# A change to a kernel

A Trainium2 kernel in raw Bass. Each change is traced through the code before it is run; then its result is given, and at the end why.

## The inputs

From the reference program:

~~~python
D_MODEL = 1024
BATCH = 1
SEQ = 512
DEPTH = 1
N_META = 16
ATT_HEADS = 4
ATT_HEAD_DIM = 64
ATT_V_DIM = 2 * ATT_HEAD_DIM
REC_HEADS = 4
REC_DK = 128
REC_DV = 128
ATT_WIDTH = ATT_HEADS * ATT_V_DIM
REC_WIDTH = REC_HEADS * REC_DV
MIX_WIDTH = ATT_WIDTH + REC_WIDTH
COL_SIZES = (
    ATT_HEADS * 2 * ATT_HEAD_DIM,
    ATT_HEADS * 2 * ATT_HEAD_DIM,
    ATT_WIDTH,
    REC_HEADS * REC_DK,
    REC_HEADS * REC_DK,
    REC_WIDTH,
    REC_WIDTH,
)
IN_COLS = sum(COL_SIZES)
SPLIT_POINTS = tuple(int(v) for v in np.cumsum(COL_SIZES)[:-1])
Q_BLOCK = 128
REC_CHUNK = 64
ROPE_THETA = 10000.0
PEER_HEADS = 8
PEER_QUERY_DIM = 256
N_KEYS = 128
N_EXPERTS = N_KEYS * N_KEYS
PEER_TOPK = 16
PEER_BLOCK = 128
EPS = 1e-6
CHUNK = 64
N_HEADS_SB = 8
HEAD_DIM_SB = 64
D_SB = N_HEADS_SB * HEAD_DIM_SB
N_GROUPS_SGU = 8
GROUP_DIM_SGU = 64
D_SGU = N_GROUPS_SGU * GROUP_DIM_SGU
SGU_CHUNK = 128
IN_WIDTHS = (D_SB, D_SB, D_SB, D_SB, D_SGU, D_SGU, D_SGU, D_MODEL, D_MODEL)
def setup_inputs(seed=0):
    out = dict(first_inputs(seed))
    for name, value in second_inputs(seed + 1).items():
        if name != "x":
            out[name + "_2"] = value
    return out
def setup_inputs(seed=0):
    import zlib
    import numpy as np
    out = dict(_drawn_inputs(seed))
    spreads = {}
    factors = {'rec_norm_w': 9.238,
     'diff_lambda_k2': 5.903,
     'diff_subln_w': 2.716,
     'sgu_ln_g_2': 3.324,
     'sgu_ln_b_2': 3.339,
     'b_spatial_2': 2.982,
     'diff_lambda_q1': 2.971,
     'ffn_norm_w': 3.597}
    for name, (base, spread) in spreads.items():
        noise = np.random.default_rng([zlib.crc32(name.encode()), seed]).standard_normal(out[name].shape)
        drawn = base * np.exp(spread * noise) if base else spread * noise
        out[name] = __import__('jax').numpy.asarray(drawn.astype(out[name].dtype))
    for name, factor in factors.items():
        out[name] = (out[name] * factor).astype(out[name].dtype)
    return out
~~~

## The kernel

This version passes the check below. Parts that the changes do not touch are left out, as marked.

~~~python
import math
from contextlib import ExitStack
import numpy as np
import concourse.bass as bass
from concourse import mybir
ALU = mybir.AluOpType
ACT = mybir.ActivationFunctionType
AXX = mybir.AxisListType.X
F32 = mybir.dt.float32
U32 = mybir.dt.uint32
I32 = mybir.dt.int32
P = 128
D = 1024
KT = D // P
SEQ = 512
NB = SEQ // P
NM = 16
T = NM + SEQ
W = 512
HA, DH = 4, 64
# ... lines 21 to 24 left out
TOP = 16
SLOTS = HP * TOP
TG = 2
TOK = P // TG
BATCH = 2
PER_HEAD = TOP // BATCH
PER_BLOCK = HP * PER_HEAD
RING = 8
LEAD = 2
HEADS = NB * HP
GATHERS = HEADS * TOP
H2, DH2 = 8, 64
NG, GC = 8, 64
EPS = 1e-6
NEG = -1e30
FMIN = -3.4028234663852886e38
LAM0 = 0.2
# ... lines 42 to 47 stand in the diff
GROUP_OF = {b: g for g in PRE for b in g}
POST_OF = {b: g for g in POST for b in g}
KEYS = [0, 1, (2, 3)]
KEYS_OF = {0: 0, 1: 1, 2: (2, 3), 3: (2, 3)}
# ... lines 52 to 58 stand in the diff
    n = heads_per_unit(b)
    return [2 * (n * u % (H2 // 2) + m) + n * u // (H2 // 2) for m in range(n)]
def units2(g):
    return [(b, u) for b in g for u in range(H2 // heads_per_unit(b))]
def tiles(name, g, *more):
    return [(name, g, *more, i) for i in range(4)]
# ... lines 65 to 67 left out
    rows, used = [], 0
    for r, row in enumerate(chain):
        want = max(used, round(len(fill) * (r + 1) / len(chain)))
        if any(use(s)[0] for s in row):
# ... lines 72 to 78 left out
    rows = [[] for _ in range(n)]
# ... lines 80 to 91 left out
    rows = [[("n0", g[0])], [("norm1", g[0])] + [("n0", b) for b in g[1:]]] + [[("norm1", b)] for b in g[1:]]
# ... lines 93 to 107 left out
    units = [(b, hh) for b in g for hh in range(HA)]
# ... lines 109 to 112 left out
        last, every = 2 * (HA * (k + 1) - 1) + 3, 1 if b == g[-1] else 2
# ... lines 114 to 124 left out
    rows = [[("n0", b)], [("norm1", b)], rf, [("fs", g)], rq[0:2], [("lam",)], rq[2:4], [("f", b)], [("fq", g)]]
# ... lines 126 to 135 left out
    first, second = key_steps(0, 0)[0:3], key_steps(0, 0)[3:6]
# ... lines 137 to 150 left out
def second_rows(g):
    n = 2 // len(g)
    rows = shared(tiles("q2", g) + tiles("k2", g), 7 // n)
# ... lines 154 to 158 left out
    gate = pairs_of(tiles("za", g), n)
# ... lines 160 to 164 left out
    for r, row in enumerate(att):
# ... lines 166 to 179 left out
    wo = tiles("wo", g, 0) + tiles("wo", g, 1)
# ... lines 181 to 184 left out
    wo = shared(wo, 6)
    for i, name in enumerate(("n1", "m1", "n2")):
        wo[2 + i] = wo[2 + i] + [(name, b)]
# ... lines 188 to 212 stand in the diff
    name, g, i = s[0], s[1], s[-1]
    nb = len(g) if isinstance(g, tuple) else 1
# ... lines 215 to 223 left out
    if name in ("ua", "ud"):
        return 0, (nb if i == 1 else 0), 1
    b = g
# ... lines 227 to 234 stand in the diff
    if len(s) == 1:
        return 0
# ... lines 237 to 254 left out
    for i, (row, w) in enumerate(zip(rows, work)):
# ... lines 256 to 266 left out
        elif s[0] in ("us", "ue"):
            self.scores = s[0] == "us"
        elif s[0] in ("zs", "zd"):
            self.rows = s[0] == "zs"
        elif s[0] in ("out", "wo", "ua", "ud"):
# ... lines 272 to 274 left out
    for row in ticks:
# ... lines 276 to 283 left out
    chosen, last = [[] for _ in ticks], 0
# ... lines 285 to 304 left out
def make_plan():
    first = [("consts",)] + flat(opening_rows()) + opening_keys()
# ... lines 307 to 313 left out
    rows = input_rows(3) + [[], []]
    for i, row in enumerate(normal_rows2(1)):
# ... lines 316 to 321 left out
    for k in range(n):
        b = k // PER_BLOCK
        out += [("dots", k), ("gelu", k)]
        if k % PER_BLOCK == 0 and b:
            out.append(("take", b - 1))
        g = k // PER_HEAD + LEAD
# ... lines 328 to 334 stand in the diff
def ends():
    a, b, w, a_at, b_at, freed, loads = 0, 0, 0, {}, {}, [], []
    for s in PLAN:
        ua, ub, ut = use(s)
# ... lines 339 to 341 left out
        if ut:
# ... lines 343 to 345 left out
            elif ub:
                freed.append(("b", b))
            else:
                w += 1
# ... lines 350 to 355 stand in the diff
        if s[0] in ("n0", "xn", "n1", "n2"):
            free[s] = last
        elif s[0] == "n3" or s[0] == "norm1" and s[1] == GROUP_OF[s[1]][0]:
# ... lines 359 to 363 left out
class Arena:
    def __init__(self, tensor, at, end):
        self.tensor, self.at, self.end = tensor, at, end
    def take(self, n):
        ap = self.tensor[:, self.at:self.at + n]
        self.at += n
        assert self.at <= self.end, (self.at, self.end)
        return ap
def cut(ap, *dims):
    names = "abcd"[:len(dims)]
    return ap.rearrange(f"p ({' '.join(names)}) -> p {' '.join(names)}", **dict(zip(names, dims)))
def build(nc, t, out):
    ctx = ExitStack()
    with ctx:
        def sb(name, words, dt=F32):
            return ctx.enter_context(nc.sbuf_tensor(name, [P, words], dt))
        def sem(name):
            return ctx.enter_context(nc.semaphore(name))
        psum_a = [ctx.enter_context(nc.psum_tensor(f"pa{i}", [P, 512], F32)) for i in range(RA)]
        psum_b = [ctx.enter_context(nc.psum_tensor(f"pb{i}", [P, 512], F32)) for i in range(RB)]
        psum_y = [ctx.enter_context(nc.psum_tensor(f"py{i}", [P, 512], F32)) for i in range(2)]
        ident = sb("ident", P)[:, :]
        tri = sb("tri", P)[:, :]
        stri = sb("stri", P)[:, :]
        h1 = cut(sb("h1", NB * D)[:, :], NB, D)
        an = sb("an", D)[:, :]
        wbuf = cut(sb("wbuf", NW * TILE)[:, :], NW, TILE)
        ring = sb("uv_rows", RING * 2 * D)
        uv_rows = cut(ring[:, :], RING, 2 * D)
        xrep = cut(sb("xrep", 2 * TG * D)[:, :], 2, TG, D)
        sc = cut(sb("sc", 2 * W)[:, :], 2, W)
        xnT = cut(sb("xnT", KT * P)[:, :], KT, P)
# ... lines 396 to 402 stand in the diff
        ffnwT = small.take(KT)
        sublnw = small.take(1)
# ... lines 405 to 409 left out
        lbt = cut(small.take(3 * HR), 3, HR)
        neg_lam = small.take(1)
# ... lines 412 to 418 stand in the diff
        gst = cut(small.take(3 * NG), 3, NG)
        mx = cut(small.take(4), 2, 2)
# ... lines 421 to 428 left out
        iota = small.take(TOP)
        token_mask = small.take(TOK)
# ... lines 431 to 436 stand in the diff
        sv = cut(tk.take(2 * TOP), 2, TOP)
# ... lines 438 to 454 left out
        S = p1.take(W)
# ... lines 456 to 493 left out
        k2T = cut(p3.take(4 * SEQ), 4, SEQ)
        v2 = cut(p3.take(NB * W), NB, W)
# ... lines 496 to 498 left out
        hT_words = p3.take(KT * P * GM2)
        q2_words = p3.take(4 * P * GM2)
        vb = cut(p3.take(W * GM2), GM2, W)
        o2_za_words = p3.take(2 * W * GM2)
        o2, za = cut(o2_za_words[:, 0:W * GM2], GM2, W), cut(o2_za_words[:, W * GM2:], GM2, W)
        zone2 = p3.take(9 * W)
        zs = cut(zone2[:, 0:2 * W], 2, W)
# ... lines 506 to 510 left out
        ub = cut(zone2[:, 0:W * GM2], GM2, W)
        zb = cut(zone2[:, 2 * W:2 * W + W * GM2], GM2, W)
        yT_words = zone2[:, 0:KT * P * GM2]
        merged = cut(zone2[:, 4 * W:4 * W + D * GM2], GM2, D)
        up_t = zone2[:, 8 * W:9 * W]
        norm_w = zone2[:, 0:D]
        xn2T = cut(o2_za_words, KT, 2 * P)
        qp2 = cut(zone2[:, 6 * W:8 * W], 4, 2 * P)
# ... lines 519 to 534 stand in the diff
        act_s, dve_s = sem("act_s"), sem("dve_s")
        rows_done = sem("rows_done")
        lam_sums, lam_exps = sem("lam_sums"), sem("lam_exps")
        f_sig, f_raw, g_done = sem("f_sig"), sem("f_raw"), sem("g_done")
        d_done, ex_done, x_ready = sem("d_done"), sem("ex_done"), sem("x_ready")
        kd_ready = sem("kd_ready")
        mx_done, wt_ready = sem("mx_done"), sem("wt_ready")
        sums_done, roots_done, mixrows = sem("sums_done"), sem("roots_done"), sem("mixrows")
        xr_done, xn_done, xr_ready = sem("xr_done"), sem("xn_done"), sem("xr_ready")
        idx_ready, gmax, gexp = sem("idx_ready"), sem("gmax"), sem("gexp")
        uv_free = sem("uv_free")
        uv_full = [sem(f"uv_full{i}") for i in range(RING)]
        dots_ready, hid_ready, mix_ready = sem("dots_ready"), sem("hid_ready"), sem("mix_ready")
        y_free = sem("y_free")
        r1_done, h1_done = sem("r1_done"), sem("h1_done")
        l_ready, w_ready = sem("l_ready"), sem("w_ready")
# ... lines 551 to 556 stand in the diff
                  ("rotm", rotm), ("tri", tri),
                  ("sublnw", sublnw), ("iota", iota), ("token_mask", token_mask), ("stri", stri),
# ... lines 559 to 563 left out
        def index(b):
            return b - GROUP_OF[b][0]
# ... lines 566 to 568 left out
        def index2(b):
            return b - POST_OF[b][0]
# ... lines 571 to 578 left out
        def before(g):
            n = PRE.index(g)
# ... lines 581 to 586 stand in the diff
            return SLOTS * (b + 1)
        def norm_weights(b, last):
            if last:
                return fw, ld_f, 16
            if b == NB - 1:
                return uv_rows[:, (GATHERS - RING) % RING, 0:D], ld_l, 16
            return (norm_w, ld_n, 16) if b == NB - 2 else (norm_w, ld_p, 16 * POST_CONSTS)
        @block.sync
        def _(sp):
# ... lines 596 to 612 stand in the diff
                    free = 0 if index(b) else ROW_BUFFER_FREE[("n0", b)]
                    sp.wait_ge(b_full, max(B_AT[("a3", before(GROUP_OF[b])[-1])], free))
                    if not index(b):
                        sp.wait_ge(xr_done, b)
                sp.dma_start(normal(b), t["x"][P * b:P * (b + 1), :]).then_inc(ld_x[index(b)], 16)
# ... lines 618 to 634 left out
            for s in PLAN:
# ... lines 636 to 646 left out
                elif s[0] == "ldpost":
# ... lines 648 to 651 left out
                    sp.dma_start(norm_w, t["finw1"].broadcast_to([P, D])).then_inc(ld_p, 16)
# ... lines 653 to 657 left out
                    load_last_norm()
                elif s[0] == "store":
# ... lines 660 to 665 stand in the diff
                    for name, dst in CONSTS:
                        sp.dma_start(dst, t[name]).then_inc(ld_c, 16)
                    load_angles((0,))
                elif s == ("rq", (0,), 3):
# ... lines 670 to 676 stand in the diff
            open_banks = []
            def a_bank():
                n = na[0]
                if n >= RA:
                    pe.wait_ge(a_free, n - RA + 1)
                na[0] += 1
                return psum_a[n % RA]
            def b_bank():
                n = nb[0]
                if n >= RB:
                    pe.wait_ge(b_free, n - RB + 1)
                nb[0] += 1
# ... lines 689 to 697 stand in the diff
                w = cut(tile(), KT, P)
                ps = a_bank()
                for k in range(KT):
                    last = mm(ps[:, 0:n], w[:, k, :], src[:, k, 0:n], k == 0, k == KT - 1)
                last.then_inc(a_full, 1)
            def rows_tile(src, g, i, n_tiles, bank, full, meta=False, k0=0):
# ... lines 704 to 715 left out
                        last.then_inc(full, 1)
                if i < n_tiles - 1:
# ... lines 718 to 723 stand in the diff
                    for k in range(4):
                        last = nc.tensor.transpose(ps[:, P * k:P * (k + 1)], src[:, P * (4 * h + k):P * (4 * h + k + 1)], ident)
                    last.then_inc(full, 1)
# ... lines 727 to 791 left out
            def rotate(src, width):
                per = W // width
                for i in range(0, HA, per):
                    mm(b_bank()[:, :], rotm, src[:, i:i + per, :], True, True).then_inc(b_full, 1)
            def scores(b, hh):
                j = index(b)
                q = cut(qT_words[:, 0:HA * P * len(GROUP_OF[b])], HA, P * len(GROUP_OF[b]))
# ... lines 799 to 808 stand in the diff
            def turned_weights(b, hh):
                n = HA * b + hh
# ... lines 811 to 845 left out
            def weighted_rows(k):
                b = k // PER_BLOCK
                first, final = k % PER_BLOCK == 0, (k + 1) % PER_BLOCK == 0
# ... lines 849 to 863 left out
            def stick_scores(b, u):
# ... lines 865 to 867 left out
                if u == 0 and b == g[0]:
                    pe.wait_ge(a_free, A_AT[("k2", g, 3)])
                ps = b_bank()
                for m, hh in enumerate(unit_heads(b, u)):
                    r = slice(DH2 * (hh % 2), DH2 * (hh % 2 + 1))
                    mm(ps[:, nk * m:nk * (m + 1)], q[r, hh // 2, P * index2(b):P * (index2(b) + 1)], k2T[r, hh // 2, 0:nk],
# ... lines 874 to 879 stand in the diff
                for c in range(heads_per_unit(b) * (b + 1)):
                    last = nc.tensor.transpose(ps[:, P * c:P * (c + 1)], ae[:, n % 2, P * c:P * (c + 1)], ident)
                last.then_inc(a_full, 1)
# ... lines 883 to 889 stand in the diff
                                  v2[:, i, DH2 * hh:DH2 * (hh + 1)], i == 0, i == b)
                last.then_inc(a_full, 1)
# ... lines 892 to 898 left out
            def gated_half(b, src):
# ... lines 900 to 902 left out
                last.then_inc(a_full, 1)
            def gated_rows(b):
                pe.wait_ge(y_ready, b + 1)
                for src in (o2, vb):
                    ps = a_bank()
                    for k in range(4):
# ... lines 909 to 914 stand in the diff
                    weighted_rows(s[1])
                    continue
# ... lines 917 to 970 left out
                elif name in COLS_2:
                    g, i = s[1:]
                    if name == "q2" and i == 0:
                        pe.wait_ge(b_free, B_AT[("n3", g[-1])])
# ... lines 975 to 981 stand in the diff
                elif name in ("ua", "ud"):
                    g, c, i = s[1:]
                    if c == 0 and i == 0:
                        pe.wait_ge(a_free, A_AT[("yt" if not is_last(g) else "yo" if name == "ua" else "yb", g[-1])])
                    src = yT_last if is_last(g) else yT_words[:, 0:KT * P * len(g)]
# ... lines 987 to 1000 left out
                elif name == "yb":
                    pe.wait_ge(b_free, B_AT[("sg", s[1])])
                    gated_half(s[1], vb)
                elif name == "yo":
                    pe.wait_ge(y_ready, s[1] + 1)
# ... lines 1006 to 1013 stand in the diff
                        pe.wait_ge(a_free, A_AT[("mt", g[-1])])
                    rows_tile(cut(hT_words[:, 0:KT * P * len(g)], KT, P * len(g)), g, i, 4, b_bank, b_full)
# ... lines 1016 to 1018 left out
        def _(act):
            na, own, mixed, sticks = [0], [0], [0], [0]
            table = [None]
            def tables(func):
                if TABLES[func] != table[0]:
                    nc.scalar.preload_act_table_set(TABLES[func])
                    table[0] = TABLES[func]
            def fn(dst, src, func, **more):
                if func in TABLES:
                    tables(func)
                return nc.scalar.activation(dst, src, func, **more)
            def bank():
                act.wait_ge(a_full, na[0] + 1)
                na[0] += 1
                return psum_a[(na[0] - 1) % RA]
            def step(ins):
                own[0] += 1
                ins.then_inc(act_s, 1)
# ... lines 1037 to 1042 stand in the diff
                return fn(rs[r, col:col + 1], rs[r, col:col + 1], ACT.Exp, scale=-0.5)
            def normal_rows(b):
                tables(ACT.Exp)
                act.wait_ge(ld_x[index(b)], 16 * sum(index(c) == index(b) for c in range(b + 1)))
# ... lines 1047 to 1052 left out
            def take_cols(name, g, i):
# ... lines 1054 to 1058 left out
                if name in ("rf", "rq"):
                    dst = (rec_k if name == "rf" else rec_q)[:, 0:len(g), P * i:P * (i + 1)]
                    src = cut(ps[:, 0:n], len(g), P)
                elif name == "ak":
                    dst, src = kT[:, i, NM + P * g[0]:NM + P * g[0] + n], ps[:, 0:n]
                else:
                    dst, src = cut(qT_words[:, 0:HA * n], HA, n)[:, i, :], ps[:, 0:n]
# ... lines 1066 to 1134 left out
            def hidden(k):
                tables(ACT.Gelu)
                act.wait_ge(dots_ready, k + 1)
                part = dots[:, BATCH * (k % 8):BATCH * (k % 8 + 1)]
                fn(part, part, ACT.Gelu).then_inc(hid_ready, 1)
            def stick_logs(b, u):
                tables(ACT.Exp)
                n = sticks[0]
                sticks[0] += 1
                g = POST_OF[b]
# ... lines 1145 to 1152 stand in the diff
                fn(e, e, ACT.Ln, bias=1.0).then_inc(l_ready, 1)
# ... lines 1154 to 1168 stand in the diff
                        if is_last(g):
                            dst = {"ub": ub_last, "zb": zb_last, "ga": ga_last[:, c, :], "gb": gb_last[:, c, :]}.get(name, dst)
                    func = {"v2": ACT.Copy, "vb": ACT.Gelu_apprx_tanh, "ub": ACT.Gelu_apprx_tanh, "za": ACT.Silu,
# ... lines 1172 to 1178 stand in the diff
            for s in PLAN:
                name = s[0]
# ... lines 1181 to 1281 left out
                elif name in ROWS_2 and s[2] == 3:
                    if s[0] == "v2" and s[1] != POST[0]:
                        act.wait_ge(idx_ready, SCORES_READ[("v2", s[1])])
                    take_rows2(s[0], s[1])
                elif name == "ln":
                    tables(ACT.Exp)
# ... lines 1288 to 1295 stand in the diff
                elif name == "zt":
                    wide = heads_per_unit(s[1]) * P * (s[1] + 1)
# ... lines 1298 to 1304 left out
                elif name in ("yt", "mt"):
                    b = s[1]
                    dst = columns(yT_words if name == "yt" else hT_words, POST_OF[b])
# ... lines 1308 to 1320 left out
        def _(dve):
            n_b, own, mixed, sticks = [0], [0], [0], [0]
            V = nc.vector
            def bank():
                dve.wait_ge(b_full, n_b[0] + 1)
                n_b[0] += 1
                return psum_b[(n_b[0] - 1) % RB]
# ... lines 1328 to 1330 left out
            def step(ins):
                own[0] += 1
                ins.then_inc(dve_s, 1)
                dve.wait_ge(dve_s, own[0])
            def columns(words, g):
                return cut(words[:, 0:KT * P * len(g)], KT, P * len(g))
# ... lines 1337 to 1360 left out
            def weighted_columns(dst, n, weights):
                for h in range(2):
                    emptied(V.tensor_tensor(dst[:, 4 * h:4 * h + 4, :], cut(bank()[:, :], 4, P)[:, :, 0:n],
                                            weights[:, 4 * h:4 * h + 4].unsqueeze(2).broadcast_to([P, 4, n]), ALU.mult))
# ... lines 1365 to 1590 left out
            def mix_weights(k):
                dve.wait_ge(hid_ready, k + 1)
                if k >= 2:
                    dve.wait_ge(uv_free, BATCH * (k - 1))
                at, col = BATCH * (k % 8), BATCH * k % (2 * SLOTS)
                step(V.tensor_tensor(wcol[:, k % 2, :], dots[:, at:at + BATCH], gate[:, col:col + BATCH], ALU.mult))
                V.tensor_tensor(mix_w[k % 2], token_mask.unsqueeze(1).broadcast_to([P, BATCH, TOK]),
                                wcol[:, k % 2, :].unsqueeze(2).broadcast_to([P, BATCH, TOK]), ALU.mult).then_inc(mix_ready, 1)
            def take_sums(b):
                dve.wait_ge(uv_free, gather_y(b))
# ... lines 1601 to 1606 stand in the diff
                g, j = POST_OF[b], index2(b)
                if b == 0:
                    dve.wait_ge(ld_p, 16 * POST_CONSTS)
                    step(V.memset(wsT[GC:P, :, 0:GC], 0.0))
                dve.wait_ge(a_free, A_AT[("vb", g, 3)])
# ... lines 1612 to 1618 left out
            def scaled_columns(b):
                j = index2(b)
                vc, _ = norm_buffers(POST_OF[b])
# ... lines 1622 to 1663 left out
            for s in PLAN:
# ... lines 1665 to 1669 left out
                elif name == "tk":
                    top_part(HP * s[1] + s[2], s[3])
# ... lines 1672 to 1677 stand in the diff
                elif name == "lam":
                    lambdas()
# ... lines 1680 to 1726 left out
                elif name == "m1":
                    b = s[1]
                    dve.wait_ge(r1_done, b + 1)
                    weights, loaded, count = norm_weights(b, 0)
# ... lines 1731 to 1744 left out
                elif name == "ya":
                    b = s[1]
                    dve.wait_ge(a_free, A_AT[("zv", b, H2 // heads_per_unit(b) - 1)])
                    V.tensor_tensor(o2[:, index2(b), :], o2[:, index2(b), :], za[:, index2(b), :], ALU.mult).then_inc(y_ready, 1)
                elif name in ("ua", "ud") and s[3] == 1:
# ... lines 1750 to 1755 stand in the diff
                    weights, loaded, count = norm_weights(b, 1)
                    dve.wait_ge(loaded, count)
                    V.scalar_tensor_tensor(h1[:, b, :], h1[:, b, :], rs[:, 17 + b:18 + b], weights, ALU.mult, ALU.mult)\
                        .then_inc(fin_ready, 1)
        @block.gpsimd
        def _(pool):
# ... lines 1762 to 1769 left out
def tile_index(s):
    at = 0
    for name, count in TILE_NAMES:
        if name == s[0]:
            return at + (s[2] if len(TILE_DIMS[name]) == 1 else s[2] * TILE_DIMS[name][1] + s[3])
        at += count
    raise KeyError(s)
# ... lines 1777 to 1785 left out
    for name, _ in TILE_NAMES:
        if name in COLS_IN:
            out += by_cols(w_in, W * COLS_IN[name])
        elif name in ROWS_IN:
            out += by_rows(w_in, W * ROWS_IN[name])
        elif name in COLS_2:
            out += by_cols(w_in_2, W * COLS_2[name])
        elif name in ROWS_2:
# ... lines 1794 to 1810 left out
    half = DH // 2
    for part in range(2):
# ... lines 1813 to 1839 left out
        "wt": weight_tiles(i["w_in"][0], i["w_out"][0], i["peer_w_query"][0], i["w_in_2"][0], i["w_up_a_2"][0],
                           i["w_up_b_2"][0], i["w_out_2"][0]),
# ... lines 1842 to 1863 left out
~~~

## The check

Each version is built for the chip and then run in the instruction-level simulator with its race detector on. The run must end, and the outputs must be finite and agree with the reference within bounds. A version can fail by a data race, a semaphore race, a deadlock, NaN or inf, wrong values, a read of memory that it has not written, or a refusal by the build. The simulator fills memory that was never written with NaN and refuses most reads of bytes that still belong to an earlier tile.

## Change 1, to the kernel above

~~~diff
--- before.py
+++ after.py
@@ -42,6 +42,7 @@
 AREA = 16896
 RA = RB = 3
 NW = 4
+XW = 7
 TILE = KT * P
 PRE = [(0,), (1,), (2, 3)]
 POST = [(0, 1), (2,), (3,)]
@@ -52,7 +53,7 @@
 COLS_IN = {"rf": 4, "rq": 3, "ak": 1, "aq": 0}
 ROWS_IN = {"av": 2, "ri": 5, "rg": 6}
 COLS_2 = {"q2": 0, "k2": 1}
-ROWS_2 = {"v2": 2, "za": 3, "ub": 4, "vb": 5, "zb": 6}
+ROWS_2 = {"q2r": 0, "k2r": 1, "v2": 2, "za": 3, "ub": 4, "vb": 5, "zb": 6}
 def heads_per_unit(b):
     return max(1, 4 // (b + 1)) if b != 2 else 1
 def unit_heads(b, u):
@@ -188,25 +189,26 @@
     return rows + wo + [[("fin", k) for k in g], [("fd", g[0])], [("fd", k) for k in g[1:]] + [("store", k) for k in g] + [("n3", b)]]
 def last_rows(b):
     g = (b,)
-    rows = [[("n1", b), ("m1", b), ("n2", b), ("n3", b)], tiles("q2", g) + tiles("k2", g)]
-    fill = [tiles(name, g) for name in ("v2", "vb", "ub", "zb", "za")]
+    rows = [[("hu", b)], tiles("q2r", g), tiles("k2r", g), [("qt", b)], tiles("v2", g), [("kt", b)]]
+    fill = [tiles(name, g) for name in ("vb", "ub", "zb", "za")]
     fill += [tiles(name, g, c) for name in ("gb", "ga") for c in range(2)]
-    fill += [[("ud", g, c, i) for i in range(2)] for c in range(2)]
-    between = {2: ("ln", b), 3: ("l2", b), 4: ("sg", b), 5: ("yb", b)}
-    units = units2(g)
-    for n in range(len(units) + 3):
+    fill += [[("ud", g, 0, i) for i in range(2)], [("ud", g, 1, 0)], [("ud", g, 1, 1)]]
+    between = {0: ("hx", b), 2: ("ln", b), 3: ("l2", b), 4: ("sg", b), 5: ("yb", b)}
+    n_units = H2
+    for n in range(n_units + 3):
         row = {4: [("fin", b - 1)], 5: [("fd", b - 1), ("store", b - 1)]}.get(n, [])
         for lag, names in ((3, ("zv",)), (2, ("zt",)), (1, ("zd", "ze"))):
-            if 0 <= n - lag < len(units):
-                row += [(name, *units[n - lag]) for name in names]
+            if 0 <= n - lag < n_units:
+                row += [(name, b, n - lag) for name in names]
         if n in between:
             row.append(between[n])
-        if n < len(units):
-            row.append(("zs", *units[n]))
+        if n < n_units:
+            row += [("zp", b, n // 2)] * (n % 2 == 0) + [("zl", b, n)]
         rows.append(row + fill[n])
     rows += [[("ya", b)], [("yo", b)]] + [[("ua", g, c, i) for i in range(2)] for c in range(2)]
-    rows += [[("mt", b)], tiles("wo", g, 0), tiles("wo", g, 1), [("fin", b), ("fd", b), ("store", b)]]
-    return rows
+    for h in range(2):
+        rows += [[("mh", b, h)]] + [[("wo", g, c, 2 * h + i) for i in range(2)] for c in range(2)]
+    return rows + [[("fl", b)]]
 def use(s):
     if len(s) == 1:
         return 0, 0, 0
@@ -227,8 +229,9 @@
     return {"norm1": (0, 2 + 2 * meta, 0), "rotk": (0, nb + meta, 0), "rotq": (0, nb, 0), "lm": (0, 2, 0),
             "kdt": (1 + meta, 0, 0), "st": (1, meta + (b != NB - 1), 0), "r3": (0, 1, 0), "a3": (0, 1, 0),
             "us": (3 if b == NB - 1 else 2, 0, 0), "ut": (2 if b == NB - 1 else 1, 0, 0), "uv": (1, 0, 0),
-            "xt": (0, 2, 0), "s1": (1, 0, 1), "n3": (0, 2, 0), "zs": (0, 1, 0), "zt": (1, 0, 0), "zv": (1, 0, 0),
-            "sg": (0, 1, 0), "yt": (2, 0, 0), "yb": (1, 0, 0), "yo": (1, 0, 0), "mt": (2, 0, 0)}.get(name, (0, 0, 0))
+            "xt": (0, 2, 0), "s1": (1, 0, 1), "n3": (0, 2, 0), "zs": (0, 1, 0), "zp": (0, 2, 0), "zt": (1, 0, 0), "zv": (1, 0, 0),
+            "sg": (0, 1, 0), "yt": (2, 0, 0), "yb": (1, 0, 0), "yo": (1, 0, 0), "mt": (2, 0, 0), "mh": (1, 0, 0),
+            "hu": (0, 2, 0), "qt": (1, 0, 0), "kt": (1, 0, 0)}.get(name, (0, 0, 0))
 def flat(rows):
     return [s for row in rows for s in row]
 def tensor_work(s):
@@ -328,7 +331,7 @@
         if g < HEADS and k % PER_HEAD < 6:
             out.append(("tk", g // HP, g % HP, k % PER_HEAD))
         out += [("mix", k), *ticks[k], ("rows", k)]
-    return first + out + [("ldlast",)] + [("take", NB - 1)] + flat(last_rows(NB - 1))
+    return first + out + [("ldlast",)] + flat(last_rows(NB - 1))
 PLAN = make_plan()
 SUMS_AT = {(s[0][0], s[1]): n + 1 for n, s in enumerate(s for s in PLAN if s[0] in ("r1", "a1"))}
 MIXED_AT = {(s[0][0], s[1]): n + 1 for n, s in enumerate(s for s in PLAN if s[0] in ("r2", "a2"))}
@@ -350,6 +353,21 @@
                 freed.append(("w", w))
     return a_at, b_at, loads, freed
 A_AT, B_AT, LOADS, FREED = ends()
+TAIL = LOADS.index(("q2r", POST[-1], 0))
+def places():
+    spots, nth, before, last, count = [], [], [], {}, {}
+    for n in range(len(LOADS)):
+        j = (n - TAIL) % (NW + XW) if n >= TAIL else 0
+        spot = j if j >= NW else (TAIL + j if n >= TAIL else n) % NW
+        spots.append(spot)
+        before.append(last.get(spot))
+        count[spot] = count.get(spot, 0) + 1
+        nth.append(count[spot])
+        last[spot] = n
+    return spots, nth, before
+SPOTS, NTH, SPOT_BEFORE = places()
+def stick_bank(b, u):
+    return B_AT[("zp", b, u // 2)] - 1 + u % 2 if b == NB - 1 else B_AT[("zs", b, u)]
 def row_buffer():
     free, last = {}, 0
     for s in PLAN:
@@ -396,7 +414,7 @@
         qp = cut(sb("qp", 4 * P)[:, :], 4, P)
         fw = sb("fw", D)[:, :]
         tk = Arena(sb("tk", 992 + 2 * BATCH * TOK), 0, 992 + 2 * BATCH * TOK)
-        small = Arena(sb("small", 1176), 0, 1176)
+        small = Arena(sb("small", 1193), 0, 1193)
         area = sb("area", AREA)
         normw = small.take(KT)
         normg2 = small.take(KT)
@@ -412,7 +430,7 @@
         lamt = small.take(4)
         eps = small.take(1)
         log08 = small.take(1)
-        ss = small.take(21)
+        ss = small.take(22)
         rs = small.take(21)
         hss = cut(small.take(2 * NB * HR), 2, NB, HR)
         hrs = cut(small.take(2 * NB * HR), 2, NB, HR)
@@ -431,6 +449,11 @@
         dots = small.take(8 * BATCH)
         expert_ids = small.take(2 * SLOTS).bitcast(I32)
         gate = small.take(2 * SLOTS)
+        last_ss = small.take(4)
+        last_tot = small.take(2)
+        last_ln, last_half, last_r1, last_r1s, last_ln2, last_s, last_s8 = (small.take(1) for _ in range(7))
+        last_v0 = small.take(1)
+        neg_ln_d = small.take(1)
         tk_words = tk.take(2 * NK + TOP * TOP)
         rows2 = cut(tk_words[:, 0:2 * NK], 2, NK)
         cand = tk_words[:, 2 * NK:]
@@ -519,16 +542,18 @@
         sc3 = [k2T[:, :, 2 * P:3 * P], cut(v2[:, 2, :], 4, P), k2T[:, :, 3 * P:], cut(v2[:, 3, :], 4, P)]
         sga = cut(q2_words, GM2, W)
         sgb = za
-        p4 = Arena(ring, 2 * D, RING * 2 * D)
+        wmore = cut(ring[:, D:D + XW * TILE], XW, TILE)
+        p4 = Arena(ring, D + XW * TILE, RING * 2 * D)
         ub_last, zb_last, vc_last, vq_last, up_last = (p4.take(W) for _ in range(5))
         ga_last, gb_last = cut(p4.take(2 * W), 2, W), cut(p4.take(2 * W), 2, W)
         yT_last, merged_last = p4.take(KT * P), p4.take(D)
+        q_rows, k_rows = p4.take(W), p4.take(W)
         consts = sem("consts")
         meta_sums, meta_roots, meta_rows = sem("meta_sums"), sem("meta_roots"), sem("meta_rows")
         ld_x, ld_m, ld_c, ld_h = [sem("ld_x0"), sem("ld_x1")], sem("ld_m"), sem("ld_c"), sem("ld_h")
         ld_i, ld_k, ld_w = sem("ld_i"), sem("ld_k"), sem("ld_w")
         ld_f, ld_n, ld_p, ld_a, ld_l = sem("ld_f"), sem("ld_n"), sem("ld_p"), sem("ld_a"), sem("ld_l")
-        w_full = [sem(f"w_full{i}") for i in range(NW)]
+        w_full = [sem(f"w_full{i}") for i in range(NW + XW)]
         w_done = sem("w_done")
         a_full, a_free = sem("a_full"), sem("a_free")
         b_full, b_free = sem("b_full"), sem("b_free")
@@ -551,6 +576,8 @@
         ln_r, ln_rt, ln_v = sem("ln_r"), sem("ln_rt"), sem("ln_v")
         y_ready = sem("y_ready")
         rf_done, fin_ready, stored = sem("rf_done"), sem("fin_ready"), sem("stored")
+        u_ready, sq_done, ss_ready, scales = sem("u_ready"), sem("sq_done"), sem("ss_ready"), sem("scales")
+        half_ready, hw_ready = sem("half_ready"), sem("hw_ready")
         block = ctx.enter_context(nc.Block())
         FIRST = (("ident", ident), ("normw", normw))
         CONSTS = (("lblog", lblog), ("lam_in", lam_in), ("recw", recw),
@@ -581,6 +608,8 @@
             return PRE[n - 1] if n else None
         def is_last(g):
             return g == POST[-1]
+        def place(n):
+            return wbuf[:, SPOTS[n], :] if SPOTS[n] < NW else wmore[:, SPOTS[n] - NW, :]
         def key_inputs(b):
             return xn2T[:, :, P * (b - 2):P * (b - 1)] if b >= 2 else xnT
         def gather_y(b):
@@ -596,17 +625,21 @@
             n = 0
             def load_tile():
                 nonlocal n
-                if n >= NW:
-                    kind, count = FREED[n - NW]
+                if SPOT_BEFORE[n] is not None:
+                    kind, count = FREED[SPOT_BEFORE[n]]
                     sp.wait_ge({"a": a_full, "b": b_full, "w": w_done}[kind], count)
+                elif SPOTS[n] >= NW:
+                    sp.wait_ge(uv_free, GATHERS - RING + 2 * BATCH)
+                if n == TAIL:
+                    sp.wait_ge(uv_full[RING - 1], 16 * (GATHERS // RING))
                 s = LOADS[n]
                 if s[0] == "sc":
-                    src, slot = t["skT"][s[2]], wbuf[:, n % NW, 0:W]
+                    src, slot = t["skT"][s[2]], place(n)[:, 0:W]
                 elif s[0] == "s1":
-                    src, slot = t["skT"][s[2]][:, 2 * P * s[3]:2 * P * (s[3] + 1)], wbuf[:, n % NW, 0:2 * P]
+                    src, slot = t["skT"][s[2]][:, 2 * P * s[3]:2 * P * (s[3] + 1)], place(n)[:, 0:2 * P]
                 else:
-                    src, slot = t["wt"][tile_index(s)], wbuf[:, n % NW, :]
-                sp.dma_start(slot, src).then_inc(w_full[n % NW], 16)
+                    src, slot = t["wt"][tile_index(s)], place(n)
+                sp.dma_start(slot, src).then_inc(w_full[SPOTS[n]], 16)
                 n += 1
             def load_x(b):
                 if b:
@@ -660,6 +693,11 @@
                     b = s[1]
                     sp.wait_ge(fin_ready, b + 1)
                     sp.dma_start(out[P * b:P * (b + 1), :], h1[:, b, :]).then_inc(stored, 16)
+                elif s[0] == "fl":
+                    for c in (1, 0):
+                        half = slice(W * c, W * (c + 1))
+                        sp.wait_ge(*((fin_ready, NB) if c else (half_ready, 1)))
+                        sp.dma_start(out[P * s[1]:P * (s[1] + 1), half], h1[:, s[1], half]).then_inc(stored, 16)
                 if use(s)[2]:
                     load_tile()
                 if s == ("rf", (0,), 3):
@@ -670,7 +708,7 @@
                     sp.dma_start(masks.bitcast(I32), t["masks"]).then_inc(ld_k, 16)
                 elif s == ("av", (0,), 3):
                     sp.dma_start(fw, t["ffnw"].broadcast_to([P, D])).then_inc(ld_w, 16)
-            sp.wait_ge(stored, 16 * NB)
+            sp.wait_ge(stored, 16 * (NB + 1))
         @block.tensor
         def _(pe):
             na, nb, nw, rows = [0], [0], [0], [0]
@@ -689,9 +727,9 @@
                 return psum_b[n % RB]
             def tile():
                 n = nw[0]
-                pe.wait_ge(w_full[n % NW], 16 * (n // NW + 1))
+                pe.wait_ge(w_full[SPOTS[n]], 16 * NTH[n])
                 nw[0] += 1
-                return wbuf[:, n % NW, :]
+                return place(n)
             def mm(o, l, r, start, stop):
                 return nc.tensor.matmul(o, l, r, start=start, stop=stop, skip_group_check=True)
             def cols_tile(src, n):
@@ -718,6 +756,21 @@
                     last.then_inc(w_done, 1)
                 else:
                     open_banks.clear()
+            def halves_tile(src, c, i, halves):
+                w = cut(tile(), 2, W)
+                if i == 0:
+                    halves[c] = b_bank()
+                    open_banks.append(c)
+                for k in range(2):
+                    last = mm(halves[c][:, :], src[:, 2 * i + k, :], w[:, k, :], i + k == 0, i == 3 and k == 1)
+                last.then_inc(*((b_full, 1) if i == 3 else (w_done, 1)))
+                if i == 3:
+                    open_banks.remove(c)
+            def quarter_transposes(src):
+                ps = a_bank()
+                for k in range(4):
+                    last = nc.tensor.transpose(ps[:, P * k:P * (k + 1)], src[:, P * k:P * (k + 1)], ident)
+                last.then_inc(a_full, 1)
             def transposes(src, bank, full):
                 for h in range(2):
                     ps = bank()
@@ -799,10 +852,11 @@
                 pe.wait_ge(b_free, B_AT[("rotq", GROUP_OF[b])])
                 end = NM + P * (b + 1)
                 lo = NM if b == NB - 1 else 0
-                for part in range(2):
+                parts = [a_bank(), a_bank()]
+                for part, ps in enumerate(parts):
                     rows_ = slice(DH * part, DH * (part + 1))
-                    ps = a_bank()
                     mm(ps[:, 0:end - lo], q[rows_, hh, P * j:P * (j + 1)], kT[rows_, hh, lo:end], True, False)
+                for ps in parts:
                     mm(ps[:, end - lo - P:end - lo], ident, tri, False, True).then_inc(a_full, 1)
                 if lo:
                     mm(a_bank()[:, 0:2 * NM], q[:, hh, P * j:P * (j + 1)], k_meta[:, hh, :, :], True, True).then_inc(a_full, 1)
@@ -874,6 +928,16 @@
                        True, False)
                     last = mm(ps[:, nk * (m + 1) - P:nk * (m + 1)], ident, stri, False, True)
                 last.then_inc(b_full, 1)
+            def paired_scores(b, pair):
+                q = cut(q2_words[:, 0:4 * P], 4, P)
+                if pair == 0:
+                    pe.wait_ge(a_free, A_AT[("kt", b)])
+                banks = [b_bank(), b_bank()]
+                for part, ps in enumerate(banks):
+                    r = slice(DH2 * part, DH2 * (part + 1))
+                    mm(ps[:, :], q[r, pair, :], k2T[r, pair, :], True, False)
+                for ps in banks:
+                    mm(ps[:, W - P:], ident, stri, False, True).then_inc(b_full, 1)
             def turned_sticks(b, u, n):
                 pe.wait_ge(w_ready, n + 1)
                 ps = a_bank()
@@ -883,7 +947,7 @@
             def stick_values(b, u, n):
                 pe.wait_ge(a_free, A_AT[("zt", b, u)])
                 ps = a_bank()
-                for m, hh in enumerate(unit_heads(b, u)):
+                for m, hh in enumerate([u] if b == NB - 1 else unit_heads(b, u)):
                     for i in range(b + 1):
                         c = (b + 1) * m + i
                         last = mm(ps[:, DH2 * m:DH2 * (m + 1)], w2T[:, n % 2, P * c:P * (c + 1)],
@@ -909,6 +973,7 @@
                         last = nc.tensor.transpose(ps[:, P * k:P * (k + 1)], src[:, index2(b), P * k:P * (k + 1)], ident)
                     last.then_inc(a_full, 1)
             transposed, sticks = 0, 0
+            halves = {}
             for s in PLAN:
                 name = s[0]
                 if name == "rows":
@@ -975,7 +1040,21 @@
                     cols_tile(cut(hT_words[:, 0:KT * P * len(g)], KT, P * len(g)), P * len(g))
                 elif name in ROWS_2:
                     g, i = s[1:]
+                    if name == "q2r" and i % 2 == 0:
+                        pe.wait_ge(b_free, B_AT[("hu", g[-1])] - 1 + i // 2)
                     rows_tile(cut(hT_words[:, 0:KT * P * len(g)], KT, P * len(g)), g, i, 4, a_bank, a_full)
+                elif name == "hu":
+                    for h in range(2):
+                        pe.wait_ge(u_ready, h + 1)
+                        ps = b_bank()
+                        for k in range(4):
+                            last = nc.tensor.transpose(ps[:, P * k:P * (k + 1)], an[:, P * (4 * h + k):P * (4 * h + k + 1)], ident)
+                        last.then_inc(b_full, 1)
+                elif name in ("qt", "kt"):
+                    pe.wait_ge(a_free, A_AT[("q2r" if name == "qt" else "k2r", POST[-1], 3)])
+                    quarter_transposes(q_rows if name == "qt" else k_rows)
+                elif name == "zp":
+                    paired_scores(*s[1:])
                 elif name in ("ga", "gb"):
                     g, c, i = s[1:]
                     rows_tile(cut(hT_words[:, 0:KT * P * len(g)], KT, P * len(g)), g, i, 4, a_bank, a_full)
@@ -1006,8 +1085,17 @@
                     gated_half(s[1], o2)
                 elif name == "mt":
                     g = POST_OF[s[1]]
-                    pe.wait_ge(b_free, B_AT[("ua" if is_last(g) else "ud", g, 1, 1)])
-                    transposes(merged_last if is_last(g) else merged[:, index2(s[1]), :], a_bank, a_full)
+                    pe.wait_ge(b_free, B_AT[("ud", g, 1, 1)])
+                    transposes(merged[:, index2(s[1]), :], a_bank, a_full)
+                elif name == "mh":
+                    b, h = s[1:]
+                    pe.wait_ge(b_free, B_AT[("ua", POST_OF[b], h, 1)])
+                    quarter_transposes(merged_last[:, W * h:W * (h + 1)])
+                elif name == "wo" and is_last(s[1]):
+                    g, c, i = s[1:]
+                    if c == 0 and i % 2 == 0:
+                        pe.wait_ge(a_free, A_AT[("mh", g[-1], i // 2)])
+                    halves_tile(cut(hT_words[:, 0:KT * P], KT, P), c, i, halves)
                 elif name == "wo":
                     g, c, i = s[1:]
                     if c == 0 and i == 0:
@@ -1037,6 +1125,39 @@
                 act.wait_ge(act_s, own[0])
             def empty(dst, src, func=ACT.Copy, scale=1.0):
                 fn(dst, src, func, scale=scale).then_inc(a_free, 1)
+            def last_scales(b):
+                act.wait_ge(uv_free, gather_y(b))
+                for c in range(2):
+                    fn(yT_last[:, W * c:W * (c + 1)], psum_y[c][:, :], ACT.Square, accum_out=last_ss[:, 2 * c:2 * c + 1])
+                for c in range(2):
+                    act.wait_ge(u_ready, c + 1)
+                    last = fn(merged_last[:, W * c:W * (c + 1)], an[:, W * c:W * (c + 1)], ACT.Square,
+                              accum_out=last_ss[:, 2 * c + 1:2 * c + 2])
+                last.then_inc(sq_done, 1)
+                act.wait_ge(ss_ready, 1)
+                step(fn(last_ln, last_tot[:, 0:1], ACT.Ln, scale=1.0 / D, bias=eps))
+                fn(last_half, last_ln, ACT.Copy, scale=-0.5)
+                fn(last_r1, last_ln, ACT.Exp, scale=-0.5)
+                step(fn(last_r1s, last_ln, ACT.Exp, scale=-1.0, bias=neg_ln_d))
+                step(fn(last_ln2, last_tot[:, 1:2], ACT.Ln, scale=last_r1s, bias=eps))
+                step(fn(last_s, last_ln2, ACT.Exp, scale=-0.5, bias=last_half))
+                fn(last_s8, last_s, ACT.Copy, scale=DH2 ** -0.5).then_inc(scales, 1)
+                act.wait_ge(scales, 1)
+            def last_store(b):
+                tables(ACT.Exp)
+                for c in range(2):
+                    act.wait_ge(b_free, B_AT[("wo", POST_OF[b], c, 3)])
+                    last = fn(yT_last[:, W * c:W * (c + 1)], h1[:, b, W * c:W * (c + 1)], ACT.Square,
+                              accum_out=ss[:, 17 + b + c:18 + b + c])
+                    if c == 0:
+                        last.then_inc(sq_done, 1)
+                step(last)
+                act.wait_ge(ss_ready, 2)
+                step(fn(last_ln, ss[:, 18 + b:19 + b], ACT.Ln, scale=1.0 / D, bias=last_v0))
+                fn(rs[:, 17 + b:18 + b], last_ln, ACT.Exp, scale=-0.5).then_inc(rf_done, 1)
+                act.wait_ge(rf_done, b + 1)
+                act.wait_ge(hw_ready, 1)
+                fn(h1[:, b, 0:W], an[:, 0:W], ACT.Copy, scale=rs[:, 17 + b:18 + b]).then_inc(half_ready, 1)
             def root_mean(src, scratch, col, r=slice(0, P)):
                 step(fn(scratch, src, ACT.Square, accum_out=ss[r, col:col + 1]))
                 step(fn(rs[r, col:col + 1], ss[r, col:col + 1], ACT.Ln, scale=1.0 / D, bias=eps[r]))
@@ -1145,8 +1266,8 @@
                 wide = heads_per_unit(b) * P * (b + 1)
                 if u == 0 and b == g[0] and not is_last(g):
                     act.wait_ge(b_free, B_AT[("sg", g[-1])])
-                act.wait_ge(b_full, B_AT[("zs", b, u)])
-                ps = psum_b[(B_AT[("zs", b, u)] - 1) % RB]
+                act.wait_ge(b_full, stick_bank(b, u))
+                ps = psum_b[(stick_bank(b, u) - 1) % RB]
                 e = ae[:, n % 2, 0:wide]
                 step(fn(e, ps[:, 0:wide], ACT.Abs))
                 step(fn(e, e, ACT.Exp, scale=-1.0))
@@ -1154,15 +1275,18 @@
             def stick_exps(b, u, n):
                 tables(ACT.Exp)
                 wide = heads_per_unit(b) * P * (b + 1)
-                act.wait_ge(b_free, B_AT[("zs", b, u)])
+                act.wait_ge(b_free, stick_bank(b, u))
                 fn(ae[:, n % 2, 0:wide], zs[:, n % 2, 0:wide], ACT.Exp).then_inc(w_ready, 1)
             def take_stick_values(b, u):
                 nh = heads_per_unit(b)
-                first = unit_heads(b, u)[0]
+                first = u if b == NB - 1 else unit_heads(b, u)[0]
                 heads = cut(o2[:, index2(b), :], H2 // 2, 2, DH2)[:, first // 2:first // 2 + nh, first % 2, :]
                 empty(heads, cut(bank()[:, 0:DH2 * nh], nh, DH2))
             def take_rows2(name, g, c=0):
                 for j, b in enumerate(g):
+                    if name in ("q2r", "k2r"):
+                        empty(q_rows if name == "q2r" else k_rows, bank()[:, :], scale=last_s8 if name == "q2r" else last_s)
+                        continue
                     dst = {"v2": v2[:, b, :]}.get(name)
                     if dst is None:
                         dst = {"vb": vb, "ub": ub, "zb": zb, "za": za, "ga": sga, "gb": sgb}[name][:, j, :]
@@ -1172,7 +1296,7 @@
                             "zb": ACT.Silu, "ga": ACT.Sigmoid, "gb": ACT.Sigmoid}[name]
                     if func in TABLES:
                         tables(func)
-                    empty(dst, bank()[:, :], func)
+                    empty(dst, bank()[:, :], func, scale=last_s if is_last(g) else 1.0)
             def columns(words, g):
                 return cut(words[:, 0:KT * P * len(g)], KT, P * len(g))
             weighed, turned = 0, 0
@@ -1288,8 +1412,19 @@
                     act.wait_ge(ln_r, s[1] + 1)
                     step(fn(gst[:, 2, :], gst[:, 1, :], ACT.Ln, scale=1.0 / GC, bias=eps))
                     fn(gst[:, 2, :], gst[:, 2, :], ACT.Exp, scale=-0.5).then_inc(ln_rt, 1)
-                elif name == "zs":
+                elif name in ("zs", "zl"):
                     stick_logs(*s[1:])
+                elif name == "hu":
+                    tables(ACT.Exp)
+                    last_scales(s[1])
+                elif name == "qt":
+                    empty(q2_words[:, 0:4 * P], bank()[:, :])
+                elif name == "kt":
+                    empty(k2T[:, :, P * s[1]:], cut(bank()[:, :], 4, P))
+                elif name == "mh":
+                    empty(columns(hT_words, POST[-1])[:, 4 * s[2]:4 * s[2] + 4, :], cut(bank()[:, :], 4, P))
+                elif name == "fl":
+                    last_store(s[1])
                 elif name == "ze":
                     stick_exps(s[1], s[2], weighed)
                     weighed += 1
@@ -1601,6 +1736,31 @@
                 for c in range(2):
                     last = V.tensor_copy(h1[:, b, W * c:W * (c + 1)], psum_y[c][:, :])
                 last.then_inc(y_free, 1)
+            def last_rows_up(b):
+                dve.wait_ge(uv_free, gather_y(b))
+                weights, loaded, count = norm_weights(b, 0)
+                dve.wait_ge(loaded, count)
+                dve.wait_ge(b_full, B_AT[("n3", b - 1)])
+                for c in range(2):
+                    V.tensor_tensor(an[:, W * c:W * (c + 1)], psum_y[c][:, :], weights[:, W * c:W * (c + 1)], ALU.mult)\
+                        .then_inc(u_ready, 1)
+                weighted_columns(columns(hT_words, POST_OF[b]), P, normg2)
+                dve.wait_ge(sq_done, 1)
+                V.tensor_tensor(last_tot, last_ss[:, 0:2], last_ss[:, 2:4], ALU.add).then_inc(ss_ready, 1)
+            def last_input(b):
+                dve.wait_ge(scales, 1)
+                step(V.tensor_scalar(h1[:, b, :], an, last_r1, None, ALU.mult))
+            def last_products(b, c):
+                half = slice(W * c, W * (c + 1))
+                if c == 0:
+                    dve.wait_ge(ld_f, 16)
+                V.tensor_tensor(an[:, half], h1[:, b, half], fw[:, half], ALU.mult).then_inc(hw_ready, 1)
+                if c == 0:
+                    dve.wait_ge(sq_done, 2)
+                    V.tensor_scalar(last_v0, ss[:, 17 + b:18 + b], 1.0 / D, EPS, ALU.mult, ALU.add).then_inc(ss_ready, 1)
+            def last_scaled(b):
+                dve.wait_ge(rf_done, b + 1)
+                V.tensor_scalar(h1[:, b, W:], an[:, W:], rs[:, 17 + b:18 + b], None, ALU.mult).then_inc(fin_ready, 1)
             def norm_buffers(g):
                 return (vc_last, vq_last) if is_last(g) else (zone2[:, 4 * W:5 * W], zone2[:, 5 * W:6 * W])
             def layer_norm(b):
@@ -1672,6 +1832,7 @@
                 elif name == "consts":
                     V.memset(ss, 0.0)
                     V.memset(eps, EPS)
+                    V.memset(neg_ln_d, -float(np.log(D)))
                     V.memset(log08, float(np.log(1.0 - LAM0))).then_inc(consts, 1)
                 elif name == "n0" and s[1] == 0:
                     normal_meta()
@@ -1750,6 +1911,14 @@
                     gated(s)
                 elif name == "wo" and s[3] == 3:
                     add_rows(s, lambda b: h1[:, b, :])
+                    if is_last(s[1]):
+                        last_products(s[1][-1], s[2])
+                elif name == "hu":
+                    last_rows_up(s[1])
+                elif name == "hx":
+                    last_input(s[1])
+                elif name == "fl":
+                    last_scaled(s[1])
                 elif name == "fd":
                     b = s[1]
                     dve.wait_ge(rf_done, b + 1)
~~~

### Trace

1. Hunks in diff order.
 - Constants: `XW = 7`; `ROWS_2` gains `q2r`, `k2r`.
 - `last_rows`: new steps `hu`, `qt`, `kt`, `hx`, `zp`, `zl`, `mh`, `fl`; `take`, `n1`, `m1`, `n2`, `n3` go for block 3. `use` gives bank counts.
 - `places`, `SPOTS`, `NTH`, `SPOT_BEFORE`, `stick_bank`: weight slots and b banks.
 - Space: `small` 1193, `ss` 22, new `last_*` words; `wmore` and a shifted `p4` over the ring.
 - Semaphores: 11 `w_full`, plus `u_ready`, `sq_done`, `ss_ready`, `scales`, `half_ready`, `hw_ready`.
 - SP: new slot waits, split final store, `stored` at 16*(NB+1).
 - PE: `place`, `halves_tile`, `quarter_transposes`, reordered `scores`, `paired_scores`, `hu`, `mh`.
 - ACT: `last_scales`, `last_store`, scaled `empty`.
 - DVE: `last_rows_up`, `last_input`, `last_products`, `last_scaled`, `neg_ln_d`.

2. Space. `small` grows 17 words; new takes are 1+4+2+7+1+1 = 16. The ring has 16384 words. `p4` starts at 1024+7168 = 8192 and takes 2560+2048+1024+1024+1024 = 7680 of 8192. `uv_rows[:, 0, 0:D]` holds the norm weights in words 0..1023 and `wmore` begins at 1024. No overlap.

3. Weight slots. For TAIL+0..3 the spot is `(TAIL+j) % 4`; TAIL+4..10 use spots 4..10; TAIL+11 returns to j=0. `SPOT_BEFORE` names the previous tile of the same spot, and `FREED` its release, so each `w_full` has one DMA in flight. Is the ring free at TAIL+4? The wait is `uv_free >= 504+4 = 508`, so gathers 504..507, slots 0..3, are consumed; `wmore` ends at word 8191, the end of slot 3. The TAIL wait `uv_full[7] >= 16*64` is met by gather 511, which depends on no tail tile. Closed.

4. Is `FREED` right for the interleaved `wo`? The order is c0i0, c0i1, c1i0, c1i1, c0i2, c0i3, c1i2, c1i3. `halves_tile` gives `w_done` for i<3 and `b_full` for i=3, and banks are taken c0 then c1, the order in which they fill. `use` for `wo`, and `TILE_NAMES`, are left out; no verdict rests there.

5. b banks. Call the order zp0a, zp0b, zp1a, zp1b, sg, zp2a, zp2b, zp3a, zp3b, ud. With RB=3, zp1b needs zp0a free (`zd` 0, row 1); zp2b needs zp1b (`zd` 3, row 4, ahead of `zp` in the row); zp3b needs zp2a (`zd` 4, row 5). DVE meets zd3, sg, zd4 in that order. `stick_bank` gives B_AT-1 for even u and B_AT for odd u. No cycle.

6. Heads. `q_rows` transposed by 128 columns gives pair p on partitions 0..63 and 64..127, heads 2p and 2p+1. `[u]` in `stick_values` and `first = u` agree. `paired_scores` writes its two row tiles to two banks, as does the new `scores`. Closed.

7. Norm algebra. `last_r1s` = exp(-ln1 - ln D) = r1²/D; `last_ln2` = ln(r1²·Σ(yw)²/D + eps); `last_s` = exp(-0.5·ln2 - 0.5·ln1) = r1·r2. `last_input` gives y·w·r1. Final sum: the Ln input is ss[21]/D + ss[20]/D + EPS. Values hold.

8. `psum_y`. Before, `take` had DVE alone copying it out. Now ACT has `act.wait_ge(uv_free, gather_y(b))` and then `fn(yT_last..., psum_y[c][:, :], ACT.Square...)`. DVE has `dve.wait_ge(uv_free, gather_y(b))` and then `V.tensor_tensor(an..., psum_y[c][:, :], ...)`. Does anything separate them? DVE's other waits are the norm load and `n3` of block 2, both normally met earlier; ACT waits on `u_ready` only after its two PSUM reads. Both engines can begin bank 0 at uv_free = 512, all four quadrants. The Trainium skill's page "PSUM — Partial Sum Buffer" states that a ScalarE read together with a VectorE read of one bank × quadrant raises the collision error and returns wrong data. This is an unordered bank conflict. Whether the detector covers two reads is not shown.

9. `an` up to `hx`. DVE's first write waits for `b_full` of `n3` of block 2, so PE has read the old rows. PE and ACT read each half after `u_ready`. `last_input` reads `an` after `scales`, which ACT raises only after waiting `u_ready >= 2`. Closed.

10. `an` at the end. `last_products(b, 1)` issues `V.tensor_tensor(an[:, half], h1..., fw...).then_inc(hw_ready, 1)`, taking `hw_ready` to 2. DVE's next step is `fl`: `dve.wait_ge(rf_done, b + 1)` and then `V.tensor_scalar(h1[:, b, W:], an[:, W:], rs[...], ...)`. Could `rf_done` = 4 imply that the product landed? ACT's route to it is `b_free` for `wo` c=1 (raised by the row addition, ahead of the product), Square, `ss_ready >= 2` (raised in `last_products(b, 0)`), Ln, Exp. ACT then waits only `hw_ready >= 1`, after raising `rf_done`. No instruction waits for `hw_ready >= 2`. The write and read of `an[:, W:]` are two consecutive DVE instructions without a completion wait linking them.

11. Does the queue close it? The Trainium skill's page "VectorE: DVE Perf Modes" says the DRAIN does not make a same-engine read after write safe and that a semaphore is needed. The code keeps that discipline: `step` waits on `dve_s` after each producer whose result is read next, as `wcol` in `mix_weights`, and ACT waits for its own `rf_done` before using `rs`. The wait on `rf_done` adds delay but no order. The suspicion stays open: a read-after-write race on every schedule, seen as unordered by a detector that works from semaphores.

12. Other final accesses. ACT writes `h1[:, b, 0:W]` after `hw_ready >= 1`, with DVE's read done. DVE's write of `h1[:, b, W:]` follows ACT's Square through `rf_done`. The stores wait `fin_ready` 4 and `half_ready` 1; `stored` reaches 80. Whether `last_products` sees the added rows depends on `emptied` and `add_rows`, which are left out.

13. `hT_words`. `mh` 0 writes columns 0..3 and `wo` i=0,1 reads 0..3; `mh` 1 writes 4..7 for i=2,3, with a wait on `A_AT[("mh", b, i // 2)]`. `q2_words` is overwritten by `qt` after PE has passed `b_free` of `hu`, so DVE's gates for block 2 are finished. Closed.

14. Weighing. Tile slots, banks, space and algebra close. Two orders are missing: the shared read of `psum_y`, met first in time and depending on treatment of two reads, and the `an[:, W:]` write then read, unordered on every schedule. The forecast is a data race, most surely at `last_scaled`. A pass would need a detector that lets DVE's own queue order that pair and ignores two PSUM reads.

Verdict before the run: it fails with a data race (chance of passing: 27 in 100).

### Result

The version failed with a data race.

~~~text
PsumBankConflict: PSUM bank conflict (core 0): DVE READ(py0) and the earlier Activation READ(py0) both use PSUM bank 6, partitions 0-31, and nothing orders them: the earlier instruction is Activation instruction #794 and engine DVE is only synchronized with Activation instructions through #793.
Prior Instruction I-7400 : ACT Activation wait:S[uv_free]>=512 out=[dt.float32@uv_rows_set+12800:[[16384, 128], [1, 512]], dt.float32@small_set+1095:[[1193, 128], [1, 1]]] in=[dt.float32@py0_set:[[512, 128], [1, 512]], 0, 1, 0] func=ActivationFunctionType.Square 
Current Instruction I-12677 : DVE TensorTensor wait:S[b_full]>=105 out=[dt.float32@an_set:[[1024, 128], [1, 512]]] in=[dt.float32@py0_set:[[512, 128], [1, 512]], dt.float32@uv_rows_set:[[16384, 128], [1, 512]]] op=AluOpType.mult  update:S[u_ready]++1
~~~

## Trying a fix

Step 8 found this: Activation #794, I-7400, is the `last_scales` Square of `py0`, and DVE I-12677 is the product in `last_rows_up`; DVE knows Activation only through #793. ACT's reads must follow `u_ready`. Steps 10 to 12 name missing DVE read-after-write waits, mended too.

~~~diff
--- before.py
+++ after.py
@@ -1129,4 +1129,5 @@
                 act.wait_ge(uv_free, gather_y(b))
                 for c in range(2):
+                    act.wait_ge(u_ready, c + 1)
                     fn(yT_last[:, W * c:W * (c + 1)], psum_y[c][:, :], ACT.Square, accum_out=last_ss[:, 2 * c:2 * c + 1])
                 for c in range(2):
@@ -1752,4 +1753,5 @@
                 step(V.tensor_scalar(h1[:, b, :], an, last_r1, None, ALU.mult))
             def last_products(b, c):
+                dve.wait_ge(b_free, B_AT[("wo", POST_OF[b], c, 3)])
                 half = slice(W * c, W * (c + 1))
                 if c == 0:
@@ -1760,4 +1762,5 @@
                     V.tensor_scalar(last_v0, ss[:, 17 + b:18 + b], 1.0 / D, EPS, ALU.mult, ALU.add).then_inc(ss_ready, 1)
             def last_scaled(b):
+                dve.wait_ge(hw_ready, 2)
                 dve.wait_ge(rf_done, b + 1)
                 V.tensor_scalar(h1[:, b, W:], an[:, W:], rs[:, 17 + b:18 + b], None, ALU.mult).then_inc(fin_ready, 1)
~~~

Each Square of `psum_y[c]` now follows DVE's product on that bank; DVE needs nothing from this ACT step before raising `u_ready`, so no cycle arises. `hw_ready` reaches 2 before `last_scaled`, and the `b_free` count is one that ACT already awaits. No space changes. The remaining risk is a later fault in code left out, such as the scratch of `fin` or the `wo` counts, that the early stop hid. Chance of passing: 66 in 100.

The patched version passed the check.

The run confirms that the patched version has no reported race; it was not run on a chip. The `u_ready` wait cures the conflict and gives up the overlap of both engines on one bank. Step 12 names no missing wait: it says "depends on `emptied` and `add_rows`, which are left out". The `b_free` hunk is therefore a guess and perhaps surplus. Neither it nor the `hw_ready` hunk was tested alone. ACT's reads need not be the later ones: DVE could instead wait in `last_rows_up` for a new semaphore that ACT raises after its two reads of `psum_y`, which was not run. The existing `sq_done` could not serve, since ACT raises it only after waiting for `u_ready`.

## Why change 1 failed

The deciding rule is in the Trainium skill's PSUM page, and the message applies it: two engines on one bank × quadrant must be ordered, even when both only read. The removed `take` kept block 3's `psum_y` to one reading engine. A chip would be harmed whenever the reads overlap: the page measured the collision error and wrong data for such a pair. This kernel on a chip: not run.

The trace in hindsight. Step 8 decided it, and its doubt whether two reads count is settled: they do.

Step 14 placed the failure "most surely at `last_scaled`", while the run stopped at the `psum_y` pair that it ranked first in time.

The second suspicion, from steps 10 and 11, was not reached by the failing run. The patched version does not have it, since `dve.wait_ge(hw_ready, 2)` now stands in `last_scaled`. That the checker would have reported it is likely, not run.

Step 4 left `use` for `wo` and `TILE_NAMES` open, and step 12 left `emptied` and `add_rows` open. The patched version passed with those lines as they are, but with a `b_free` wait added ahead of the product, so the run does not show whether the row addition was already ordered.

To carry over. When a change lets two of TensorE, ScalarE and VectorE access one PSUM bank × quadrant, check that semaphores order the two accesses, directly or through a chain, even if both only read; a shared wait on the producer does not.
